# A change to a kernel

A Trainium2 kernel in Tile for eight cores. Each change is traced through the code before it is run; then its result is given, and at the end why.

## The inputs

From the reference program:

~~~python
D_MODEL = 1024
BATCH = 1
SEQ = 1024
DEPTH = 1
HEAD_DIM = 64
ATT_HEADS = 8
ATT_WIDTH = ATT_HEADS * HEAD_DIM
RWKV_HEADS = 8
RWKV_WIDTH = RWKV_HEADS * HEAD_DIM
MIX_WIDTH = ATT_WIDTH + RWKV_WIDTH
D_FF = 2816
N_DIRS = 2
DECAY_LORA = 64
ICLR_LORA = 64
GATE_LORA = 128
DILATED_PATTERNS = ((128, 1), (512, 4), (2048, 16))
ROPE_THETA = 10000.0
NORM_EPS = 1e-6
GN_EPS = 64e-5
ATT_IN = 3 * ATT_WIDTH
RWKV_IN = 3 * RWKV_WIDTH + N_DIRS * DECAY_LORA + N_DIRS * ICLR_LORA + GATE_LORA
IN_WIDTH = ATT_IN + RWKV_IN
kernel_name = "hymba_rwkv7_dilated_macaron_block"
_drawn_inputs = setup_float32
def setup_float32(seed: int = 0) -> dict:
    key = jax.random.key(0)
    keys = iter(jax.random.split(key, 40))
    def rnd(shape, scale):
        return scale * jax.random.normal(next(keys), (DEPTH,) + shape, jnp.float32)
    def gain(shape):
        return 1.0 + rnd(shape, 0.05)
    def unif(shape, lo, hi):
        return jax.random.uniform(next(keys), (DEPTH,) + shape, jnp.float32, lo, hi)
    x = jax.random.normal(next(keys), (BATCH, SEQ, D_MODEL), jnp.float32)
    return {
        "x": x,
        "ffn1_pre_g": gain((D_MODEL,)),
        "ffn1_w_gate": rnd((D_MODEL, D_FF), D_MODEL ** -0.5),
        "ffn1_w_up": rnd((D_MODEL, D_FF), D_MODEL ** -0.5),
        "ffn1_w_down": rnd((D_FF, D_MODEL), D_FF ** -0.5),
        "ffn1_post_g": gain((D_MODEL,)),
        "mix_pre_g": gain((D_MODEL,)),
        "w_in": rnd((D_MODEL, IN_WIDTH), D_MODEL ** -0.5),
        "rwkv_mu_prev": unif((RWKV_IN,), 0.0, 0.5),
        "rwkv_mu_next": unif((RWKV_IN,), 0.0, 0.5),
        "rwkv_w0": unif((N_DIRS, RWKV_WIDTH), -4.0, 1.0),
        "rwkv_w2": rnd((N_DIRS, DECAY_LORA, RWKV_WIDTH), 0.5 * DECAY_LORA ** -0.5),
        "rwkv_a0": rnd((N_DIRS, RWKV_WIDTH), 0.3),
        "rwkv_a2": rnd((N_DIRS, ICLR_LORA, RWKV_WIDTH), 0.5 * ICLR_LORA ** -0.5),
        "rwkv_g2": rnd((GATE_LORA, RWKV_WIDTH), GATE_LORA ** -0.5),
        "rwkv_k_k": 0.85 + rnd((RWKV_WIDTH,), 0.05),
        "rwkv_k_a": gain((RWKV_WIDTH,)),
        "rwkv_r_k": rnd((RWKV_HEADS, HEAD_DIM), 0.1),
        "rwkv_lnx_w": gain((RWKV_WIDTH,)),
        "rwkv_lnx_b": rnd((RWKV_WIDTH,), 0.02),
        "attn_out_g": gain((ATT_WIDTH,)),
        "w_out": rnd((MIX_WIDTH, D_MODEL), MIX_WIDTH ** -0.5),
        "mix_post_g": gain((D_MODEL,)),
        "ffn2_pre_g": gain((D_MODEL,)),
        "ffn2_w_gate": rnd((D_MODEL, D_FF), D_MODEL ** -0.5),
        "ffn2_w_up": rnd((D_MODEL, D_FF), D_MODEL ** -0.5),
        "ffn2_w_down": rnd((D_FF, D_MODEL), D_FF ** -0.5),
        "ffn2_post_g": gain((D_MODEL,)),
    }
def setup_float32(seed=0):
    import zlib
    import numpy as np
    out = dict(_drawn_inputs(seed))
    spreads = {}
    factors = {'rwkv_w2': 4.219,
     'rwkv_k_k': 123.809,
     'rwkv_k_a': 2.857,
     'rwkv_lnx_w': 3.8,
     'rwkv_lnx_b': 23.374,
     'ffn2_post_g': 3.939,
     'attn_out_g': 3.042,
     'rwkv_r_k': 4.221}
    for name, (base, spread) in spreads.items():
        noise = np.random.default_rng([zlib.crc32(name.encode()), seed]).standard_normal(out[name].shape)
        drawn = base * np.exp(spread * noise) if base else spread * noise
        out[name] = __import__('jax').numpy.asarray(drawn.astype(out[name].dtype))
    for name, factor in factors.items():
        out[name] = (out[name] * factor).astype(out[name].dtype)
    return out
def setup_inputs():
    return {k: jnp.asarray(v).astype(jnp.bfloat16) for k, v in setup_float32(0).items()}
~~~

## The kernel

This version passes the check below. Parts that the changes do not touch are left out, as marked.

~~~python
import math
import ml_dtypes
import numpy as np
import concourse.bass as bass
from concourse import mybir
from concourse.libnrt import PhysicalAddress, logical_to_physical_core_id
from concourse.replica_groups import get_dma_mask_from_physical
A = mybir.AluOpType
F = mybir.ActivationFunctionType
X = mybir.AxisListType.X
BF = mybir.dt.bfloat16
F32 = mybir.dt.float32
# ... lines 13 to 17 left out
def _route(arm, src, dst):
    base = arm.logical - arm.logical % 8
# ... lines 20 to 42 left out
def _consts():
# ... lines 44 to 53 left out
    i64 = (s == t).astype(float)
# ... lines 55 to 66 left out
    parts = dict(ident=ident, sel_r=sel_r, sel_k=sel_k, i64=i64,
                 mm=np.concatenate([-lt, le], 1), mn=np.concatenate([lt, le], 1), mx=-gt,
# ... lines 69 to 75 left out
def kernel(tc, ins, outs):
    nc = tc.nc
    PE, V, ACT, G, SP = nc.tensor, nc.vector, nc.scalar, nc.gpsimd, nc.sync
# ... lines 79 to 84 left out
    with ExitStack() as top:
# ... lines 86 to 100 left out
        def C(k):
            a, b = off[k]
            return con[:, a:b] if b <= EARLY else con2[:, a - EARLY:b - EARLY]
# ... lines 104 to 117 left out
        class Ordered:
            def __init__(self, eng):
                self.eng, self.last = eng, None
            def __getattr__(self, name):
                fn = getattr(self.eng, name)
# ... lines 123 to 155 left out
        def transpose_in(xn, gb, psum, tag):
            hT = []
            for i in range(2):
# ... lines 159 to 162 left out
                d_ = V.tensor_tensor(t[:], pt[:], gb[:, 4 * i:4 * i + 4].unsqueeze(2).broadcast_to([128, 4, 128]), A.mult)
                hT.append(t)
                evac = d_
            return (lambda k: hT[k // 4][:, k % 4, :]), evac
        def postnorm(pf, gq, src, scale, dst):
# ... lines 168 to 175 left out
            def fin(keep, then):
                for i in range(2):
                    d_ = V.scalar_tensor_tensor(keep[:, HH[i]], pg[i][:], r[:], src[:, HH[i]], A.mult, A.add)
# ... lines 179 to 197 left out
        lnw, lnb, ago = (cp.tile([128, 64], BF, name=n_) for n_ in ("lnw", "lnb", "ago"))
# ... lines 199 to 226 left out
        def load(o_, i_, n=2):
            d_ = SP.dma_start(out=o_, in_=i_)
            for _ in range(min(n, len(small))):
                a_, b_ = small.pop(0)
                SP.dma_start(out=a_, in_=b_)
            return d_
        def load_wi(a_, b_, g=None):
# ... lines 234 to 244 left out
        while small:
            a_, b_ = small.pop(0)
# ... lines 247 to 250 left out
        with tc.psum_pool(name="f1a", bufs=1) as pfp, tc.psum_pool(name="f1b", bufs=3) as ps:
# ... lines 252 to 264 left out
            for j in range(2):
                ss = sp.tile([128, 1], F32, name="ss1", bufs=2)
                junk = wp1.tile([128, D], BF, name="junk1", bufs=2)
                ACT.activation(junk[:], xs2[:, j, :], F.Square, scale=1.0 / 32, accum_out=ss[:])
                V.tensor_scalar(ss[:], ss[:], 1e-6, None, A.add)
                r = sp.tile([128, 1], F32, name="rs_r", bufs=2)
                G.tensor_tensor(r[:], ss[:], mhalf[:, 0:1], A.pow)
                V.tensor_scalar(rdf[:, j], C("ident"), r[:], None, A.mult)
            aT = wp1.tile([128, 11, 256], BF, name="aT1")
            gus = []
            for i, (f0, nf) in enumerate(F1):
                for j in range(nf):
# ... lines 277 to 281 left out
                    gus.append((f0 + j, gu))
                    if f0 + j == 1:
                        pr = pfp.tile([128, 256], F32, name="pr")
                        PE.matmul(pr[:], onf[:], rdf[:], start=True, stop=True)
                        V.tensor_copy(rbc[:].rearrange("p a b -> p (a b)"), pr[:])
                    if f0 + j < 1:
                        continue
                    for c, gu in gus:
                        gn = wp1.tile([128, 2, 256], F32, name="gn", bufs=2)
                        V.tensor_tensor(gn[:], gu[:], rbc[:].rearrange("p a b -> p (a b)").unsqueeze(1).broadcast_to([128, 2, 256]), A.mult)
                        sl = wp1.tile([128, 256], BF, name="sl", bufs=2)
                        ACT.activation(sl[:], gn[:, 0], F.Silu)
# ... lines 294 to 300 left out
            with tc.collective(replica_groups=GRP, shared_outs=[f_[:] for f_ in fall], sems=2, stream="pair") as cc:
                for hh in range(2):
                    down(1, hh)
                    if hh == 0:
                        ACT.activation(fmine[hh][:], pf2[1][hh][:], F.Copy)
# ... lines 306 to 313 left out
                g1 = G.tensor_copy(sp.tile([1, 1], BF, name="gate_b")[:], fmine[1][0:1, 0:1])
            for hh in range(2):
                down(0, hh, False)
            for hh in range(2):
                PE.matmul(pf2[0][hh][:], C("ident"), fall[hh][:], start=False, stop=True)
# ... lines 319 to 324 left out
            ACT.activation(pcol[:], pcp[:], F.Copy)
            ACT.activation(pcb[:], pcp[:], F.Copy)
            G.tensor_tensor(cen[:, 0:3], pcol[:, 0:3], pcol[:, 3:6], A.add)
            G.tensor_tensor(cen[:, 3:5], pcol[:, 6:10:2], pcol[:, 7:10:2], A.add)
            G.tensor_scalar(cen[:], cen[:], -1.0, 1.0, A.mult, A.add)
            a0c, kkc, kac = (pcol[:, i:i + 1] for i in range(10, 13))
            omka = cp.tile([128, 1], F32, name="omka")
            G.tensor_scalar(omka[:], kac, -1.0, 1.0, A.mult, A.add)
# ... lines 333 to 337 left out
        ex = exs.enter_context(tc.sbuf_pool(name="ex", bufs=1, reuse_waits="tile"))
        ex2s = ExitStack()
        ex2 = ex2s.enter_context(tc.sbuf_pool(name="ex2", bufs=1, reuse_waits="tile"))
# ... lines 341 to 348 left out
        G.memset(lm[:], 0.0)
        qT, kT = ex.tile([64, 1024], BF, name="qT"), ex.tile([64, 1024], BF, name="kT")
        G.memset(mineA[:, :, 192:196], 1.0)
        HF = [slice(0, 64), slice(64, 128)]
        v3 = lambda ap: ap.rearrange("p (a b) -> p a b", b=128)
        c16 = lambda ap: ap.rearrange("p (c t) -> p c t", t=64)
        cs = lambda c: slice(64 * c, 64 * c + 64)
        hs = lambda h: slice(512 * h, 512 * h + 512)
        bc = lambda k, n: C(k).unsqueeze(1).broadcast_to([128, n, off[k][1] - off[k][0]])
        def E(name, shape=(128, 1024), dt=BF):
            pool = ex if name in ("dv", "zv", "sgd", "prod", "AR", "be", "ka", "DC") else ex2
            return pool.tile(list(shape), dt, name=name, tag=dict(tmp="th").get(name, name))
        oPE, oV, oACT, oG = (Ordered(e_) for e_ in (nc.tensor, nc.vector, nc.scalar, nc.gpsimd))
        with tc.psum_pool(name="zps", bufs=7) as zp, tc.psum_pool(name="zpt", bufs=1) as zpt:
            hT, evac = transpose_in(hb, gpm, zp, "zt")
            rz = rstd_of(sumsq([t[:] for t in hb]))
            ACT.activation(dum[:], rz[0:1, :], F.Sigmoid)
            keep(h1, evac)
# ... lines 367 to 374 left out
            ACT.activation(lt_[:], zt[:, 0:384], F.Copy, scale=rz[:])
# ... lines 376 to 378 left out
            def zout(o, dst, on_act, behind=None, zt=None):
                zt = zcols(o, 512, behind) if zt is None else zt
                z3 = zt[:].rearrange("p (c d) -> p c d", d=64)
                if on_act:
                    ACT.activation(dst, z3, F.Copy, scale=rz[:])
# ... lines 384 to 387 left out
            for l in range(3):
                zt_i = PE.transpose(zl[:, l, :], lt_[:, 128 * l:128 * l + 128], C("ident"))
            for l in range(3):
                ACT.activation(lm[:, l, 1:129], zl[:, l, :], F.Copy, scale=cen[:, l:l + 1])
            for l in range(3):
                V.scalar_tensor_tensor(lm[:, l, 2:130], zl[:, l, :], pcol[:, l:l + 1], lm[:, l, 2:130], A.mult, A.add)
                V.scalar_tensor_tensor(lm[:, l, 0:128], zl[:, l, :], pcol[:, 3 + l:4 + l], lm[:, l, 0:128], A.mult, A.add)
            with tc.collective(replica_groups=GRP, shared_outs=[everyR[:], lall[:], everyA[:]], sems=3) as cc:
                r1, r2, r3 = cc.sems
                cc.remote_dma_broadcast_einops(lall[:].rearrange("p r l f -> p r (l f)"), lm[:].rearrange("p l f -> p (l f)"),
                                               remote_sem=r2, repeat="R p f -> S p R f")
                for j, o in ((2, 2560), (1, 2048)):
                    zout(o, mineR[:, :, 64 * j:64 * j + 64], True, zt_i)
                cc.remote_dma_broadcast_einops(everyR[:], mineR[:], remote_sem=r1, rearrange="R p S f -> S p R f")
# ... lines 402 to 404 left out
                for j, (rk, v_) in enumerate(((pcol[:, 6:7], pcol[0:64, 8:9]), (pcol[:, 7:8], pcol[0:64, 9:10]), (cen[:, 3:4], cen[0:64, 4:5]))):
                    V.tensor_scalar(dkr[:, 0, j], C("sel_k"), rk, None, A.mult)
                    V.tensor_scalar(dkr[:, 1, j], C("sel_r"), rk, None, A.mult)
                    V.tensor_scalar(dv[:, j], C("i64")[0:64], v_, None, A.mult)
# ... lines 409 to 411 left out
                ZU = lambda shape=(128, 512), dt=F32: zp.tile(list(shape), dt, name="zt")
                tc.no_sync_barrier()
                PE, V, ACT, G = oPE, oV, oACT, oG
                V.tensor_tensor(lall[:, 1:8, :, 1], lall[:, 1:8, :, 1], lall[:, 0:7, :, 129], A.add)
                V.tensor_tensor(lall[:, 0:7, :, 128], lall[:, 0:7, :, 128], lall[:, 1:8, :, 0], A.add)
                th, sgd, sgw, aa = E("th"), E("sgd"), E("sgw", (128, 8, 128)), E("aa")
                zrk, zv = E("zrk", (128, 1026)), E("zv", (64, 1026))
                for t in (zrk, zv):
                    G.memset(t[:, 0:1], 0.0)
                    G.memset(t[:, 1025:1026], 0.0)
                pls = []
                ACT.activation(v3(th[:]), lall[:, :, 0, 1:129], F.Tanh)
                for hh in range(2):
                    pl = ZU()
                    PE.matmul(pl[:], wbd[:, 1, :], lall[:, 4 * hh:4 * hh + 4, 1, 1:129], start=True, stop=True)
                    pls.append(pl)
                ACT.activation(aa[:, hs(0)], pls[0][:], F.Sigmoid, bias=a0c)
                for hh in range(2):
                    pl = ZU((128, 4, 128))
                    PE.matmul(pl[:], on1[:], w0r[:].unsqueeze(1).broadcast_to([1, 4, 128]), start=True, stop=False)
                    for i in range(4):
                        PE.matmul(pl[:, i, :], th[:, 512 * hh + 128 * i:512 * hh + 128 * i + 128], wbd[:, 0, :], start=False, stop=(i == 3))
                    ACT.activation(sgw[:, 4 * hh:4 * hh + 4, :], pl[:], F.Sigmoid)
                    if hh == 0:
                        pt = ZU((128, 1024), BF)
                        for i in range(8):
                            PE.transpose(pt[:, 128 * i:128 * i + 128], everyR[:, i, 0:128], C("ident"))
                        V.tensor_copy(zrk[:, 1:1025], pt[:])
                ACT.activation(aa[:, hs(1)], pls[1][:], F.Sigmoid, bias=a0c)
                ACT.activation(v3(sgd[:]), lall[:, :, 2, 1:129], F.Sigmoid)
                pv = zpt.tile([64, 1024], BF, name="zl")
                for i in range(8):
                    PE.transpose(pv[:, 128 * i:128 * i + 128], everyR[:, i, 128:192], C("ident"))
                K2, R2, sqk, kx = E("K2"), E("R2"), E("sqk"), E("kx")
                def taps(u, hh):
                    pk = ZU()
                    for i, j in ((0, 0), (2, 1), (1, 2)):
                        a_ = 512 * hh + (0, 2, 1)[j]
                        PE.matmul(pk[:], dkr[:, u, j], zrk[:, a_:a_ + 512], start=(j == 0), stop=(j == 2))
# ... lines 451 to 453 left out
                AR = E("AR", (128, 16, 2, 64))
                be, ka, prod = E("be"), E("ka"), E("prod")
                pks = [taps(0, hh) for hh in range(2)]
                for hh in range(2):
                    V.tensor_copy(K2[:, hs(hh)], pks[hh][:])
                    ACT.activation(sqk[:, hs(hh)], K2[:, hs(hh)], F.Square, scale=kkc)
                G.tensor_scalar(tmp[:], aa[:], kac, omka[:], A.mult, A.add)
# ... lines 461 to 466 left out
                ssm, rdg = E("ssm", (128, 8), F32), E("rdg", (128, 8, 128))
                V.tensor_scalar(ssm[:], pss[:], 1e-24, None, A.max)
                for hh in range(2):
                    q4 = slice(4 * hh, 4 * hh + 4)
                    G.tensor_tensor(ssm[:, q4], ssm[:, q4], mhalf[:, q4], A.pow)
                V.tensor_tensor(kd[:], K2[:], tmp[:], A.mult)
                pd = []
                for q in range(4):
                    pl = ZU((128, 2, 2, 128))
                    for i in range(2):
                        for dd in range(2):
                            PE.matmul(pl[HF[dd], i].rearrange("p a b -> p (a b)"), sgw[:, 2 * q + i, HF[dd]], C("u%d" % dd), start=True, stop=True)
                    ACT.activation(v3(EX[:])[:, 2 * q:2 * q + 2], pl[:, :, 1], F.Exp, scale=-CW)
                    pd.append(pl)
                for q, pl in enumerate(pd):
                    ACT.activation(v3(EI[:])[:, 2 * q:2 * q + 2], pl[:, :, 0], F.Exp, scale=-CW)
                    ACT.activation(v3(Ei[:])[:, 2 * q:2 * q + 2], pl[:, :, 0], F.Exp, scale=CW)
                rinv = []
                for hh in range(2):
                    pk = taps(1, hh)
                    q4 = slice(4 * hh, 4 * hh + 4)
                    V.tensor_tensor(rdg[:, q4], bc("ident", 4), ssm[:, q4].unsqueeze(2).broadcast_to([128, 4, 128]), A.mult)
                    if hh:
                        V.tensor_tensor(ka[:, hs(0)], kd[:, hs(0)], Ei[:, hs(0)], A.mult)
                    V.tensor_copy(R2[:, hs(hh)], pk[:])
                    pl = ZU()
                    PE.matmul(pl[:], on128[:], rdg[:, q4, :], start=True, stop=True)
                    rinv.append(pl)
                zpart(zk, 512, range(4, 8))
                zout(512, mineA[:, :, 64:128], True, zt=zk)
                DC = E("DC", (128, 16), F32)
                c8 = [slice(0, 8), slice(8, 16)]
                for hh in range(2):
                    h_, c_ = hs(hh), c8[hh]
                    V.tensor_tensor(kk[:, h_], kx[:, h_], rinv[hh][:], A.mult)
                    V.tensor_tensor(kka[:, h_], kk[:, h_], aa[:, h_], A.mult)
# ... lines 503 to 511 stand in the diff
                G.tensor_copy(DC[64:128], c16(EI[64:128])[:, ::-1, 0])
                trig = gate(cc.last_trigger)
                PE, V, ACT, G = nc.tensor, nc.vector, nc.scalar, nc.gpsimd
                cc.wait_inc(r3, 16, acquire=[everyA[:]])
        ex2s.close()
        wins.close()
        pre = top.enter_context(tc.sbuf_pool(name="pre", bufs=1, side="right", reuse_waits="tile"))
        G2 = [(0, 4), (4, 4), (8, 4), (12, 4), (16, 6)]
        s2g = ins["ffn2_w_gate"][0].rearrange("(k p) n -> p k n", p=128)
        s2u = ins["ffn2_w_up"][0].rearrange("(k p) n -> p k n", p=128)
        s2d = ins["ffn2_w_down"][0].rearrange("(c p) n -> p c n", p=128)
        gqm, gq2 = grow("mix_post_g", pool=pre), grow("ffn2_post_g", pool=pre)
        wo = pre.tile([128, 8, D], BF, name="wo_t")
        for s_ in range(2):
            d_ = SP.dma_start(out=wo[64 * s_:64 * s_ + 64], in_=ins["w_out"][0][512 * s_:512 * s_ + 512, :].rearrange(
                "(c d) n -> d c n", d=64))
            after(d_, trig)
        w2 = []
        def load_gu(i, pool, trig):
            f0, nf = G2[i]
            t = pool.tile([128, 2, 8, nf * 128], BF, name=f"w2gu{i}")
            for u, sr in enumerate((s2g, s2u)):
                after(SP.dma_start(out=t[:, u], in_=sr[:, :, f0 * 128:(f0 + nf) * 128]), trig)
            w2.append(t)
        NPRE = 3
        for i in range(NPRE):
            load_gu(i, pre, trig)
        PE, V, ACT, G = oPE, oV, oACT, oG
        with ExitStack() as mx:
# ... lines 541 to 567 stand in the diff
                            fn(pw[HF[dd], c, :], HF[dd], 15 - k if rev and dd else k)
                    evac(pw, slice(b * nb, (b + 1) * nb))
            o_b = off["bias"][0] - EARLY
            mq, nmq = B("mq", (128, 2, 8), F32), B("nmq", (128, 8), F32)
            srow, prow, pT = {}, {}, {}
            max_todo = [(a_, b_) for a_ in range(8) for b_ in range(2)]
            def att_max(n):
                for _ in range(n):
                    qt, hh = max_todo.pop(0)
                    if hh == 0:
                        srow[qt] = bp.tile([128, 1024], F32, name=f"s{qt}", tag="s", bufs=2)
                    s_ps = PA()
                    PE.matmul(s_ps[:], qT[:, 128 * qt:128 * qt + 128], kT[:, hs(hh)], start=True, stop=True)
                    y0 = o_b + 896 - 128 * qt + 512 * hh
                    V.tensor_tensor_reduce(srow[qt][:, hs(hh)], s_ps[:], con2[:, y0:y0 + 512], 1.0,
                                           mq[:, 0, qt:qt + 1] if hh else -1e30, A.add, A.max, mq[:, hh, qt:qt + 1])
                    if hh:
                        G.tensor_scalar(nmq[:, qt:qt + 1], mq[:, 1, qt:qt + 1], -0.125 / KAPPA, None, A.mult)
            def att_exp(qt):
                prow[qt] = bp.tile([128, 1024], BF, name=f"p{qt}", tag="p", bufs=2)
                ACT.activation(prow[qt][:], srow[qt][:], F.Exp, bias=nmq[:, qt:qt + 1], scale=0.125 / KAPPA)
            def att_tr(qt, alloc, on_act=True):
                pt = alloc((128, 1024), BF)
                for kt in range(8):
                    PE.transpose(pt[:, 128 * kt:128 * kt + 128], prow[qt][:, 128 * kt:128 * kt + 128], C("ident"))
                pT[qt] = bp.tile([128, 1024], BF, name=f"pT{qt}", tag="pT", bufs=2)
                if on_act:
                    ACT.activation(pT[qt][:], pt[:], F.Copy)
                else:
                    V.tensor_copy(pT[qt][:], pt[:])
            qk4 = everyA[:, :, 0:128].rearrange("p r (u f) -> p r u f", f=32)
            t1, t2 = B("t1"), B("t2")
            t24 = t2[:].rearrange("p (r u f) -> p r u f", u=4, f=32)
            sn4 = C("sin").rearrange("p (r u f) -> p r u f", u=4, f=32)
            for e in range(2):
                G.tensor_tensor(t24[:, :, e::2, :], qk4[:, :, 1 - e::2, :], sn4[:, :, e::2, :], A.mult)
            G.tensor_tensor(v3(t1[:]), everyA[:, :, 0:128], v3(C("cos")), A.mult)
            def turn(u):
                dst = (qT, kT)[u]
                pt = PA((64, 1024), BF)
                for i in range(8):
                    PE.transpose(pt[:, 128 * i:128 * i + 128], t1[:, 128 * i + 64 * u:128 * i + 64 * u + 64], C("ident"))
                V.tensor_copy(dst[:], pt[:])
# ... lines 611 to 622 stand in the diff
                    for dd in range(2):
                        for j in range(3):
                            o = 64 * (8 * b + c) + (0, 2, 1)[j]
                            mm(pw[HF[dd], c, :], zv[:, o:o + 64], dv[:, j], j == 0, j == 2)
                ACT.activation(Vt[:, 8 * b:8 * b + 8], pw[:], F.Copy)
            def tok(src, dst, dve):
                pw = PA((128, 16, 64), BF)
                for c in range(16):
                    for dd in range(2):
                        PE.transpose(pw[HF[dd], c, :], src(HF[dd], c), C("i64")[HF[dd]])
                if dve:
                    V.tensor_scalar(dst, pw[:], dve, None, A.mult)
                else:
                    ACT.activation(dst, pw[:], F.Copy)
            f_az = lambda: tok(lambda p, c: AR[p, c, 0, :], AZ[:, :, 0, :], -1.0)
            f_bt = lambda: tok(lambda p, c: be[p, cs(c)], Bt[:], 1.0)
            f_kt = lambda: tok(lambda p, c: ka[p, cs(c)], Kt[:], 0)
            f8 = lambda ap: ap.unsqueeze(1).broadcast_to([128, 8, 64])
            gate, bon = B("gate", (128, 8, 64)), B("bon", (128, 8), F32)
            base, lg = B("base", (128, 8, 64), F32), B("lg", (128, 8, 64), F32)
            def f_gate():
                pg_ = PA((128, 8, 64))
                for i in range(8):
                    PE.matmul(pg_[:, i, :], sgd[:, 128 * i:128 * i + 128], g2s[:], start=True, stop=True)
                ACT.activation(gate[:], pg_[:], F.Copy)
                pb_ = PA((128, 8))
                for i in range(8):
                    PE.matmul(pb_[:, i:i + 1], prod[:, 128 * i:128 * i + 128], pcb[:, 13:14], start=True, stop=True)
                V.tensor_scalar(bon[:], pb_[:], 0.5, None, A.mult)
                for e in range(2):
                    p = HF[e]
                    G.tensor_tensor(base[p], Vt[p, e::2], bon[p].unsqueeze(2).broadcast_to([64, 8, 64]), A.mult)
# ... lines 655 to 751 stand in the diff
                    mm(o, C("i64")[p], AR[p, c, 1, :], True, False)
                    mm(o, WU[p, c, 0, :], MT[p, c, 64:128], False, True)
                each(gf, 64, lambda pw, s_: ACT.activation(GT[:, s_, :], pw[:], F.Copy), [b], PA)
            Sa, Sc = B("Sa", (128, 16, 64)), B("Sc", (128, 16, 64))
            pis.close()
            pcp = mxs.enter_context(tc.psum_pool(name="pcp", bufs=1))
            ptp = mxs.enter_context(tc.psum_pool(name="ptp", bufs=2))
            py = mxs.enter_context(tc.psum_pool(name="py", bufs=1))
            PTP = lambda shape=(128, 512), dt=F32: ptp.tile(list(shape), dt, name="ptp", tag="ptp")
            Yp = [py.tile([128, 4, 64], F32, name=f"Yp{i}") for i in range(2)]
            def yout(c):
                j = c // 2
                pos = (0, j - 2) if 2 <= j < 6 else (1, j if j < 2 else j - 4)
                o = Yp[pos[0]][64 * (c % 2):64 * (c % 2) + 64, pos[1], :]
                mm(o, NT[:, c, 64:128], Vt[:, c, :], True, False)
                mm(o, MT[:, c, 64:128], WU[:, c, 1, :], False, False)
                if c in (0, 15):
                    mm(o, GT[HF[c == 0], c, :], Sa[HF[c == 0], 15, :], False, True)
                else:
                    mm(o, GT[:, c, :], Sc[:, c, :], False, True)
            def spread(n):
                if n < 15:
                    G.tensor_copy(Sc[0:64, n, :], Sa[0:64, n, :])
                    G.tensor_copy(Sc[64:128, 15 - n, :], Sa[64:128, n, :])
            ymine = B("ymine", (128, 8, 128))
            Ys, ysq, st = B("Ys", (128, 8, 64), F32), B("ysq", (128, 8, 64), F32), B("st", (128, 4, 8), F32)
            oa, osq = B("oa", (128, 8, 64), F32), B("osq", (128, 8, 64), F32)
            rd, st2 = B("rd", (128, 8), F32), B("st2", (128, 2, 8), F32)
            b4 = lambda ap: ap.unsqueeze(2).broadcast_to([128, 4, 64])
            def group_norm(g):
                yp = Yp[g]
                q4 = slice(4 * g, 4 * g + 4)
                s0, s1, s2, s3 = (st[:, i, q4] for i in range(4))
                ys, yq = Ys[:, q4], ysq[:, q4]
                if g == 0:
                    pick, ys_, b4_ = (lambda t: t[:, 2:6]), ys, b4(s2)
                else:
                    x2 = lambda ap: ap.rearrange("p (x a) d -> p x a d", a=2)
                    pick, ys_, b4_ = (lambda t: x2(t)[:, 0::3]), x2(ys), x2(b4(s2))
                yield lambda: (ACT.activation(yq, yp[:], F.Square, scale=0.125), V.tensor_reduce(s0, yp[:], X, A.add))
                yield lambda: (V.tensor_scalar(s0, s0, 1.0 / 64, None, A.mult), V.tensor_reduce(s1, yq, X, A.add))
# ... lines 793 to 801 stand in the diff
                if j == 0:
                    pos_[b] = py.tile([128, 4, 65], F32, name=f"po{b}", tag="po")
                for kt in range(8):
                    PE.matmul(pos_[b][:, j, :], pT[qt][:, 128 * kt:128 * kt + 128], everyA[:, kt, 128:193], start=(kt == 0), stop=(kt == 7))
            def att_tail(b):
                q4 = slice(4 * b, 4 * b + 4)
                s0, s1 = st2[:, 0, q4], st2[:, 1, q4]
                po = pos_[b]
                yield lambda: (V.reciprocal(rd[:, q4], po[:, :, 64]), V.tensor_tensor(oa[:, q4], po[:, :, 0:64], b4(rd[:, q4]), A.mult))
# ... lines 811 to 859 stand in the diff
                for l_ in (last, small_ops):
                    if l_:
                        l_.pop(0)()
            with tc.collective(replica_groups=GRP, shared_outs=[yall[:]], sems=1) as cc:
                (r1,) = cc.sems
                cc.remote_dma_broadcast_einops(yall[:], ymine[:], remote_sem=r1, rearrange="R p S f -> S p R f")
                trig = cc.last_trigger
                cc.wait_inc(r1, 16, acquire=[yall[:]])
        PE, V, ACT, G = nc.tensor, nc.vector, nc.scalar, nc.gpsimd
        exs.close()
        with tc.sbuf_pool(name="wp2", bufs=1, reuse_waits="tile") as wp2:
            for i in range(NPRE, len(G2)):
# ... lines 872 to 877 left out
            with tc.psum_pool(name="ops", bufs=1) as op:
                yT = []
                for i in range(2):
                    pt = op.tile([128, 4, 128], BF, name=f"pty{i}")
                    for c in range(4):
                        PE.transpose(pt[:, c, :], yall[:, 4 * i + c, :], C("ident"))
# ... lines 884 to 886 left out
                    else:
                        ACT.activation(t[:], pt[:], F.Copy)
                    yT.append(t)
# ... lines 890 to 895 left out
            with tc.psum_pool(name="f2a", bufs=1) as pfp, tc.psum_pool(name="f2b", bufs=4) as ps:
                hT, evac = transpose_in(hb, gp2, ps, "gu")
                r = rstd_of(sumsq([t[:] for t in hb]))
                ACT.activation(dum[:], r[0:1, :], F.Silu)
                keep(h2, evac)
                rdf = wp2.tile([128, 128], F32, name="rdf")
                V.tensor_scalar(rdf[:], C("ident"), r[:], None, A.mult)
                rbc = wp2.tile([128, 128], F32, name="rbc")
                aT = wp2.tile([128, 22, 128], BF, name="aT2")
                for i, (f0, nf) in enumerate(G2):
                    for j in range(0, nf, 2):
# ... lines 907 to 912 left out
                        if i + j == 0:
                            pr = ps.tile([128, 128], F32, name="pr", tag="gu")
                            PE.matmul(pr[:], onf[:], rdf[:], start=True, stop=True)
                            V.tensor_copy(rbc[:], pr[:])
                        gn = wp2.tile([128, 2, 2, 128], F32, name="gn", bufs=2)
                        V.tensor_tensor(gn[:], gu[:], rbc[:].unsqueeze(1).unsqueeze(1).broadcast_to([128, 2, 2, 128]), A.mult)
                        sl = wp2.tile([128, 2, 128], BF, name="sl2", bufs=2)
                        ACT.activation(sl[:], gn[:, 0], F.Silu)
                        G.tensor_tensor(aT[:, f0 + j:f0 + j + 2, :], sl[:], gn[:, 1], A.mult)
# ... lines 922 to 927 left out
        with tc.sbuf_pool(name="fin", bufs=1) as fp:
# ... lines 929 to 939 left out
~~~

## The check

Each version is built for the chip and then run in the instruction-level simulator with its race detector on. The run must end, and the outputs must be finite and agree with the reference within bounds. A version can fail by a data race, a semaphore race, a deadlock, NaN or inf, wrong values, a read of memory that it has not written, or a refusal by the build. The simulator fills memory that was never written with NaN and refuses most reads of bytes that still belong to an earlier tile. Tile gives a tile its slot at its first write; tiles of one tag take their slots in the order in which the code first writes them, while other ready work may be reordered; a deadlock over slots is found when the kernel is built.

## Change 1, to the kernel above

~~~diff
--- before.py
+++ after.py
@@ -503,9 +503,9 @@
                     V.tensor_tensor(AR[:, c_, 0, :], c16(kk[:])[:, c_], c16(EX[:])[:, c_], A.mult)
                     V.tensor_tensor(be[:, h_], kka[:, h_], Ei[:, h_], A.mult)
                     V.tensor_tensor(AR[:, c_, 1, :], c16(R2[:])[:, c_], c16(EI[:])[:, c_], A.mult)
+                ACT.activation(zv[:, 1:1025], pv[:], F.Copy)
                 zout(1024, mineA[:, :, 128:192], True)
                 V.tensor_tensor(ka[:, hs(1)], kd[:, hs(1)], Ei[:, hs(1)], A.mult)
-                ACT.activation(zv[:, 1:1025], pv[:], F.Copy)
                 cc.remote_dma_broadcast_einops(everyA[:], mineA[:], remote_sem=r3, rearrange="R p S f -> S p R f")
                 G.tensor_tensor(prod[:], R2[:], kd[:], A.mult)
                 G.tensor_copy(DC[0:64], c16(EI[0:64])[:, :, 63])
@@ -541,27 +541,26 @@
             bp = mx.enter_context(tc.sbuf_pool(name="bp", bufs=1, reuse_waits="tile"))
             pa = mx.enter_context(tc.psum_pool(name="pa", bufs=2))
             pis = ExitStack()
-            pu = pis.enter_context(tc.psum_pool(name="pu", bufs=3))
-            pi = pis.enter_context(tc.psum_pool(name="pi", bufs=3))
+            px = pis.enter_context(tc.psum_pool(name="px", bufs=2))
+            pyr = pis.enter_context(tc.psum_pool(name="pyr", bufs=2))
             TAG = dict(
-                       lg="t2", osq="t1", WU="Nr", base="Xb", ysq="Kt", Ys="t3", oa="Y",  rdg="f", prod="f", aa="g",
-                       X0="X", X1="X", X2="X", X3="X", X4="X", X5="X", Y1="Y", Y2="Y", Y3="Y", Y4="Y",
-                       Rc="R", R1="R", R2i="R", R3="R", R4="R", R5="R")
+                       lg="t2", osq="t1", WU="Nr", base="Xb", ysq="Kt", Ys="t3", oa="Bt", rdg="f", prod="f", aa="g",
+                       X0="X", X1="X", X2="X", X3="X", X4="X", X5="X")
             def B(name, shape=(128, 1024), dt=BF):
                 t = TAG.get(name, name)
-                return bp.tile(list(shape), dt, name=name, tag=t, bufs=2 if t in "XYR" else 1)
-            def U(shape=(128, 512), dt=F32):
-                return pu.tile(list(shape), dt, name="u", tag="u")
+                return bp.tile(list(shape), dt, name=name, tag=t, bufs=2 if t in ("X", "YR", "Tt") else 1)
             def PA(shape=(128, 512), dt=F32):
                 return pa.tile(list(shape), dt, name="pa", tag="pa")
-            def PI(shape=(128, 512), dt=F32):
-                return pi.tile(list(shape), dt, name="pi", tag="pi")
+            def PX(shape=(128, 512), dt=F32):
+                return px.tile(list(shape), dt, name="px", tag="px")
+            def PYR(shape):
+                assert tuple(shape[1:]) == (8, 128)
+                return pyr.tile([128, 8, 128], F32, name="pyr", tag="pyr")
             def mm(o, l, r, start=True, stop=True):
                 PE.matmul(o, l, r, start=start, stop=stop)
-            def each(fn, per, evac, only=None, alloc=None, rev=False):
-                nb = 512 // per
+            def each(fn, per, evac, only=None, alloc=None, rev=False, nb=8):
                 for b in range(16 // nb) if only is None else only:
-                    pw = (alloc or U)((128, nb, per))
+                    pw = alloc((128, nb, per))
                     for c in range(nb):
                         for dd in range(2):
                             k = b * nb + c
@@ -611,12 +610,12 @@
             fl = lambda ap: ap.rearrange("p u t -> p (u t)")
             MT, NT, Nr = B("MT", (128, 16, 128)), B("NT", (128, 16, 128)), B("Nr", (128, 16, 128))
             Vt, AZ, Bt, Kt = B("Vt", (128, 16, 64)), B("AZ", (128, 16, 2, 64)), B("Bt", (128, 16, 64)), B("Kt", (128, 16, 64))
-            Xn, Rc = B("X0", (128, 16, 64)), B("Rc", (128, 16, 64))
+            Xn = B("X0", (128, 16, 64))
             def evn(pw, s_):
                 ACT.activation(Nr[:, s_, :], pw[:], F.Copy)
                 G.tensor_tensor(NT[:, s_, :], Nr[:, s_, :], bc("mn", 4), A.mult)
             def f_n(b):
-                each(lambda o, p, c: mm(o, ka[p, cs(c)], fl(AR[p, c])), 128, evn, [b], PA)
+                each(lambda o, p, c: mm(o, ka[p, cs(c)], fl(AR[p, c])), 128, evn, [b], PA, False, 4)
             def f_v(b):
                 pw = PA((128, 8, 64))
                 for c in range(8):
@@ -655,97 +654,107 @@
                 G.tensor_tensor(base[:], base[:], f8(lnb[:]), A.add)
                 G.tensor_tensor(base[:], base[:], gate[:], A.mult)
                 G.tensor_tensor(lg[:], gate[:], f8(lnw[:]), A.mult)
-            nop = lambda: None
-            XL, YL, RL = [Xn], [None], [Rc]
-            UP = (U, PI)
+            X_, YR = {0: Xn}, {}
+            def YRt(i):
+                if i not in YR:
+                    YR[i] = bp.tile([128, 16, 2, 64], BF, name=f"YR{i}", tag="YR", bufs=2)
+                return YR[i]
             def f_mt(b):
                 each(lambda o, p, c: mm(o, be[p, cs(c)], fl(AR[p, c])), 128,
-                     lambda pw, s_: V.tensor_tensor(MT[:, s_, :], pw[:], bc("mm", 4), A.mult), [b], UP[b // 2])
+                     lambda pw, s_: V.tensor_tensor(MT[:, s_, :], pw[:], bc("mm", 8), A.mult), [b], PYR)
             def f_x0(b):
                 each(lambda o, p, c: mm(o, AR[p, c, 0, :], be[p, cs(c)]), 64,
-                     lambda pw, s_: V.tensor_tensor(Xn[:, s_, :], pw[:], bc("mx", 8), A.mult), [b], UP[b])
-            Yap = lambda i, p, c: YL[i][p, c, :] if i else MT[p, c, 0:64]
+                     lambda pw, s_: V.tensor_tensor(Xn[:, s_, :], pw[:], bc("mx", 8), A.mult), [b], PX)
+                c_ = slice(8 * b, 8 * b + 8)
+                V.tensor_tensor(YRt(1)[:, c_, 1, :], MT[:, c_, 0:64], bc("i64", 8), A.add)
+            def radd(i, s_, pr):
+                V.tensor_tensor(YRt(i + 1)[:, s_, 1, :], pr, YR[i][:, s_, 1, :], A.add)
             def f_xy(i, b):
-                if b == 0:
-                    XL.append(B(f"X{i}", (128, 16, 64)))
-                    if i < 5:
-                        YL.append(B(f"Y{i}", (128, 16, 64)))
-                each(lambda o, p, c: mm(o, Yap(i - 1, p, c), XL[i - 1][p, c, :]), 64,
-                     lambda pw, s_: ACT.activation(XL[i][:, s_, :], pw[:], F.Copy), [b], UP[b])
-                if i < 5:
-                    each(lambda o, p, c: mm(o, XL[i - 1][p, c, :], Yap(i - 1, p, c)), 64,
-                         lambda pw, s_: ACT.activation(YL[i][:, s_, :], pw[:], F.Copy), [b], UP[b])
+                if i not in X_:
+                    X_[i] = B(f"X{i}", (128, 16, 64))
+                Yp_ = (lambda p, c: MT[p, c, 0:64]) if i == 1 else (lambda p, c: YR[i - 1][p, c, 0, :])
+                each(lambda o, p, c: mm(o, Yp_(p, c), X_[i - 1][p, c, :]), 64,
+                     lambda pw, s_: ACT.activation(X_[i][:, s_, :], pw[:], F.Copy), [b], PX)
+                if i == 1:
+                    each(lambda o, p, c: mm(o[:, 0:64], X_[0][p, c, :], MT[p, c, 0:64]), 128,
+                         lambda pw, s_: ACT.activation(YRt(1)[:, s_, 0, :], pw[:, :, 0:64], F.Copy), [b], PYR)
+                elif i < 5:
+                    def ev(pw, s_):
+                        ACT.activation(YRt(i)[:, s_, 0, :], pw[:, :, 0:64], F.Copy)
+                        radd(i - 1, s_, pw[:, :, 64:128])
+                    each(lambda o, p, c: mm(o, X_[i - 1][p, c, :], fl(YR[i - 1][p, c])), 128, ev, [b], PYR)
+                else:
+                    f_r(4, b)
             def f_r(i, b):
-                if b == 0:
-                    RL.append(B("R2i" if i == 2 else f"R{i}", (128, 16, 64)))
-                each(lambda o, p, c: mm(o, XL[i][p, c, :], RL[i - 1][p, c, :]), 64,
-                     lambda pw, s_: V.tensor_tensor(RL[i][:, s_, :], pw[:], RL[i - 1][:, s_, :], A.add), [b], UP[b])
+                each(lambda o, p, c: mm(o[:, 0:64], X_[i][p, c, :], YR[i][p, c, 1, :]), 128,
+                     lambda pw, s_: radd(i, s_, pw[:, :, 0:64]), [b], PYR)
             mxs, mx = mx, att_max
             def f_az1(b):
                 each(lambda o, p, c: mm(o, NT[p, c, 0:64], Vt[p, c, :]), 64,
-                     lambda pw, s_: ACT.activation(AZ[:, s_, 1, :], pw[:], F.Copy, scale=-1.0), [b], UP[b])
-            for h in range(2):
-                f_mt(2 * h)
-                f_mt(2 * h + 1)
-                f_n(2 * h)
-                f_n(2 * h + 1)
-                f_x0(h)
+                     lambda pw, s_: ACT.activation(AZ[:, s_, 1, :], pw[:], F.Copy, scale=-1.0), [b], PX)
+            WU = B("WU", (128, 16, 2, 64))
+            def f_wu(b):
+                def ev(pw, s_):
+                    for k in range(2):
+                        a_ = s_.start + 4 * k
+                        o = WU[:, a_:a_ + 4].rearrange("p c u t -> p c (u t)")
+                        if k:
+                            V.tensor_copy(o, pw[:, 4:8])
+                        else:
+                            ACT.activation(o, pw[:, 0:4], F.Copy)
+                each(lambda o, p, c: mm(o, YR[6][p, c, 1, :], fl(AZ[p, c])), 128, ev, [b], PYR)
             f_v(0)
-            for h in range(2):
-                c_ = slice(8 * h, 8 * h + 8)
-                V.tensor_tensor(Rc[:, c_], MT[:, c_, 0:64], bc("i64", 8), A.add)
+            f_mt(0)
+            f_x0(0)
+            f_n(0)
+            f_n(1)
+            f_mt(1)
+            f_x0(1)
+            f_v(1)
             f_xy(1, 0)
-            f_v(1)
+            f_n(2)
+            f_n(3)
+            f_xy(2, 0)
             f_xy(1, 1)
-            f_xy(2, 0)
-            f_r(1, 0)
+            f_gate()
+            f_xy(3, 0)
             f_xy(2, 1)
-            f_r(1, 1)
             V.tensor_tensor(t1[:], t1[:], t2[:], A.add)
-            f_xy(3, 0)
-            f_r(2, 0)
             turn(0)
-            f_xy(3, 1)
-            f_r(2, 1)
             turn(1)
             f_xy(4, 0)
-            f_r(3, 0)
+            f_xy(3, 1)
             f_az()
+            mx(1)
+            f_xy(5, 0)
             f_xy(4, 1)
-            f_r(3, 1)
             f_bt()
-            f_xy(5, 0)
-            f_r(4, 0)
-            f_xy(5, 1)
-            f_r(4, 1)
+            mx(1)
             f_az1(0)
             f_r(5, 0)
+            f_xy(5, 1)
             f_az1(1)
+            mx(1)
+            f_kt()
+            f_wu(0)
             f_r(5, 1)
-            f_kt()
-            WU = B("WU", (128, 16, 2, 64))
-            def wu_evac(pw, s_):
-                o = WU[:, s_].rearrange("p c u t -> p c (u t)")
-                if (s_.start // 4) % 2:
-                    V.tensor_copy(o, pw[:])
-                else:
-                    ACT.activation(o, pw[:], F.Copy)
-            for b in range(4):
-                each(lambda o, p, c: mm(o, RL[5][p, c, :], fl(AZ[p, c])), 128, wu_evac, [b], UP[b // 2])
-            mx(2)
+            mx(1)
+            f_wu(1)
+            mx(1)
             PT, Q = B("PT", (128, 16, 64)), B("Q", (128, 16, 64), F32)
-            def pf_(o, p, c):
-                mm(o, C("i64")[p], C("i64")[p], True, False)
-                mm(o, WU[p, c, 0, :], Bt[p, c, :], False, True)
             def qf(o, p, c):
                 mm(o, Kt[p, c, :], Vt[p, c, :], True, False)
                 mm(o, Bt[p, c, :], WU[p, c, 1, :], False, True)
-            for b in range(2):
-                each(pf_, 64, lambda pw, s_: ACT.activation(PT[:, s_, :], pw[:], F.Copy), [b], U, True)
+            def f_pt(b, alloc):
+                each(lambda o, p, c: mm(o, WU[p, c, 0, :], Bt[p, c, :]), 64,
+                     lambda pw, s_: ACT.activation(PT[:, s_, :], pw[:], F.Copy), [b], alloc, True)
+            def f_q(b, alloc):
                 each(qf, 64, lambda pw, s_: V.tensor_tensor(Q[:, s_, :], pw[:], DC[:, s_].unsqueeze(2).broadcast_to([128, 8, 64]), A.mult),
-                     [b], PI, True)
-            mx(2)
+                     [b], alloc, True)
+            f_q(0, PX)
+            f_pt(0, PX)
             att_exp(0)
+            att_exp(1)
             GT = B("GT", (128, 16, 64))
             def f_gt(b):
                 def gf(o, p, c):
@@ -793,9 +802,10 @@
                 yield lambda: (V.tensor_tensor(s3, s0, s0, A.mult), V.tensor_tensor(s1, s1, s3, A.subtract),
                                V.tensor_scalar(s1, s1, 0.0, 64e-5, A.max, A.add), G.tensor_tensor(s2, s1, mhalf[:, q4], A.pow))
                 yield lambda: V.tensor_tensor(ys, yp[:], b4(s0), A.subtract)
-                yield lambda: V.tensor_tensor(ys_, ys_, pick(lg[:]), A.mult)
-                yield lambda: V.tensor_tensor(ys_, ys_, b4_, A.mult)
-                yield lambda: V.tensor_tensor(pick(ymine[:, :, 64:128]), ys_, pick(base[:]), A.add)
+                W = V if g else G
+                yield lambda: W.tensor_tensor(ys_, ys_, pick(lg[:]), A.mult)
+                yield lambda: W.tensor_tensor(ys_, ys_, b4_, A.mult)
+                yield lambda: W.tensor_tensor(pick(ymine[:, :, 64:128]), ys_, pick(base[:]), A.add)
             pos_ = {}
             def att_pv(qt):
                 b, j = divmod(qt, 4)
@@ -811,49 +821,42 @@
                 yield lambda: ACT.activation(osq[:, q4], oa[:, q4], F.Square)
                 yield lambda: V.tensor_reduce(s0, osq[:, q4], X, A.add)
                 yield lambda: (V.tensor_scalar(s0, s0, 1.0 / 64, 1e-6, A.mult, A.add), G.tensor_tensor(s1, s0, mhalf[:, q4], A.pow))
-                yield lambda: V.tensor_tensor(oa[:, q4], oa[:, q4], ago[:].unsqueeze(1).broadcast_to([128, 4, 64]), A.mult)
-                yield lambda: V.tensor_tensor(ymine[:, q4, 0:64], oa[:, q4], b4(s1), A.mult)
+                W = V if b else G
+                yield lambda: W.tensor_tensor(oa[:, q4], oa[:, q4], ago[:].unsqueeze(1).broadcast_to([128, 4, 64]), A.mult)
+                yield lambda: W.tensor_tensor(ymine[:, q4, 0:64], oa[:, q4], b4(s1), A.mult)
             small_ops = []
+            T_ = lambda k, *a: lambda: att_tr(k, PTP, *a)
+            E_ = lambda k: lambda: att_exp(k)
+            P_ = lambda k: lambda: att_pv(k)
+            M_ = lambda: mx(1)
+            plan = {0: [M_, T_(0)], 1: [M_, E_(2), lambda: f_q(1, PA)], 2: [M_, T_(1), P_(0), lambda: f_pt(1, PA)], 3: [M_, E_(3), P_(1)],
+                    4: [M_, T_(2), lambda: f_gt(0)], 5: [M_, E_(4), P_(2)], 6: [M_, T_(3), lambda: f_gt(1)], 7: [M_, E_(5), P_(3)],
+                    8: [M_, T_(4)], 9: [M_, E_(6)], 10: [M_, T_(5), P_(4)], 11: [E_(7), P_(5)], 12: [T_(6)], 13: [T_(7, False), P_(6)], 14: [P_(7)]}
             V.tensor_copy(Sa[:, 1, :], Q[:, 0, :])
-            att_tr(0, PTP)
-            att_exp(1)
             for i in range(15):
                 if i:
+                    Tt = B("Tt", (128, 64), F32)
+                    V.scalar_tensor_tensor(Tt[:], Sa[:, i, :], DC[:, i:i + 1], Q[:, i, :], A.mult, A.add)
+                    spread(i)
                     pc = pcp.tile([128, 64], F32, name="pc", tag="pc")
                     for p in HF:
                         mm(pc[p, :], PT[p, i, :], Sa[p, i, :])
-                    V.scalar_tensor_tensor(Sa[:, i + 1, :], pc[:], DC[:, i:i + 1], Q[:, i, :], A.mult, A.add)
-                spread(i + 1)
-                k = i // 2
-                if i % 2 == 0:
-                    if i < 12:
-                        mx(1)
-                    if k < 7:
-                        att_tr(k + 1, PTP, i < 12)
-                else:
-                    if i < 12:
-                        mx(1)
-                        att_exp(k + 2)
-                    if k < 7:
-                        if k == 0:
-                            att_pv(0)
-                        att_pv(k + 1)
-                if i in (1, 2):
-                    f_gt(i - 1)
-                if i == 3:
-                    f_gate()
-                if i == 6:
+                    V.scalar_tensor_tensor(Sa[:, i + 1, :], pc[:], DC[:, i:i + 1], Tt[:], A.mult, A.add)
+                for f in plan[i]:
+                    f()
+                if i == 8:
                     small_ops += att_tail(0)
-                if i >= 7:
-                    yout(i + 1 if i < 14 else 15)
-                    yout(14 - i)
-                if i == 11:
+                if i >= 8:
+                    yout(i if i < 14 else 14)
+                    yout(15 - i)
+                if i == 12:
                     small_ops += group_norm(0)
-                if i == 13:
-                    small_ops += att_tail(1)
                 for _ in range(3 if i > 11 else 2):
                     if small_ops:
                         small_ops.pop(0)()
+            yout(15)
+            yout(0)
+            small_ops += att_tail(1)
             warm(PA, Sa[:, 8:16, :], 16)
             last = list(group_norm(1))
             while small_ops or last:
~~~

### Trace

1. The diff, in order.
- The `zv` copy from `pv` moves ahead of `zout(1024, ...)`, on ACT.
- `pu`/`pi` (3+3 banks) become `px` (2 tiles of one bank) and `pyr` (2 tiles `[128, 8, 128]` F32).
- Tags `Y` and `R` go. `YR` has two slots, `oa` moves to tag `Bt`, `Tt` is new, and `each` gets `nb=8`.
- `Rc` is dropped, and `f_n` passes `nb=4`.
- The inverse chain uses `YR[i][..., 0, :]` and `YR[i][..., 1, :]`. `f_wu`, `f_q` and `f_pt` are new, the identity leaves `PT`, and the call order of all stages changes.
- Tails use G for half 0.
- The recurrence adds `Tt`, and `plan` drives attention work.

2. `zv` move. `pv` is filled by eight transposes well above, and the halo columns 0 and 1025 are memset on G. Readers come in `f_v`. The same ACT instruction only comes earlier, so it closes.

3. PSUM. A `pyr` tile is 8*128*4 = 4096 B, two banks, so `pyr` takes 4, `px` 2 and `pa` 2: 8 banks exactly. After `pis.close()`: `pcp` 1, `ptp` 2, `Yp0`, `Yp1`, `po` 3, `pa` 2, again 8. In `pyr`, chunk c starts at 512*c bytes; c=3 ends at 2048, so no matmul crosses a bank. Each matmul there is a lone start/stop, so clearing bits elsewhere in the bank costs nothing. G never gets a PSUM operand in the tails: `ys_`, `lg`, `base`, `oa` and `ago` are SBUF tiles.

4. SBUF. `YR` is 2 x 4096 B = 8192. The removed `Y` and `R` were 2 x 2048 each, also 8192. `Tt` adds 2 x 256 B. `oa` is 8*64*4 = 2048 B, equal to `Bt`. Growth is small.

5. Algebra. `f_x0` sets YR1[1] = MT + I = R0. `f_xy(2)` multiplies X1 with YR1, giving Y2 and X1ᵀR0, and `radd(1)` stores R1 in YR2[1]. `f_xy(3)` gives R2 in YR3, `f_xy(4)` R3 in YR4, `f_xy(5)` calls `f_r(4)` for R4 in YR5, and `f_r(5)` puts R5 in YR6, which `f_wu` reads. The old chain ended at R5 too. In the recurrence, old `(I+P)S*DC + Q` equals new `P S*DC + (S*DC + Q)`. The values agree.

6. Attention counts. `mx(1)` appears five times before the loop and `M_` in plan 0 to 10, eleven times: 16, the length of `max_todo`. `E_(2)` at i=1 has 7 done and needs 6; `E_(5)` at i=7 has 13 and needs 12; `E_(7)` at i=11 has 16. `prow` slot reuse: `E_(2)` follows `T_(0)`, and `E_(7)` follows `T_(5)`. `po` for half 1 is written at i=10, after the tail's first op at i=8.

7. `yout` at i=8 takes 8 and 7, at i=11 takes 11 and 4, so chunks 4 to 11 stand before `group_norm(0)` at i=12. At i=14 it takes 14 and 1, then 15 and 0 after the loop. For chunk 8, `Sc[0:64, 8]` comes from `spread(8)` and `Sc[64:128, 8]` from `spread(7)`. Covered.

8. Slots written ahead of an old tile's last reader: `srow`. Two slots; `srow[2]` is first written by the fifth `mx(1)`, yet `att_exp(0)`, reader of `srow[0]`, is traced afterwards. Can ACT get there while V stands? V's share of `f_wu(1)` precedes the fifth reduce. PE then runs `f_q(0)` and `f_pt(0)` in the two `px` slots, both last held by `f_az1` results that ACT evacuated. ACT copies `PT` and reaches `att_exp(0)`; its `nmq` comes from the second `mx`. V is then released. No cycle.

9. `lg` shares one-slot tag `t2`. `f_gate` writes `lg` on G before `V.tensor_tensor(t1[:], t1[:], t2[:], A.add)` is traced. V's ops up to that add need nothing from G behind `lg`, so by itself this resolves.

10. Tag `X`, two slots. `f_xy(2, 0)` writes X2 on ACT, over X0, while `f_xy(1, 1)` still has to read X0 on PE. Its `px` and `pyr` slots were vacated by `f_xy(1, 0)` evacuations earlier on ACT, so PE passes on and X0 is released. This too resolves.

11. Tag `YR`, two slots: YR1 and YR2 hold them after `f_xy(2, 0)`. Next come, in code order, `f_xy(3, 0)` and then `f_xy(2, 1)`. The first creates YR3 through `ACT.activation(YRt(i)[:, s_, 0, :], pw[:, :, 0:64], F.Copy)` with i=3, needing YR1's slot. Who still uses YR1? `f_xy(2, 1)`: its matmuls take `fl(YR[1][p, c])` for chunks 8 to 15, and `radd(1, ...)` executes `V.tensor_tensor(YRt(2)[:, s_, 1, :], pr, YR[1][:, s_, 1, :], A.add)`. So YR1 is released only after a V instruction of `f_xy(2, 1)`.

12. Can that V instruction run first? V is `oV = Ordered(nc.vector)` here. `f_xy(3, 0)` has already traced `radd(2, ...)` on V, writing YR3[:, 0:8, 1]. With the queue held in trace order, `radd(1)` of half 1 stands behind `radd(2)` of half 0. `radd(2)` needs YR3's slot; the slot needs YR1's release; the release needs `radd(1)` of half 1. The chain closes on itself. Unlike steps 8 to 10, the freeing instruction sits on the same ordered engine behind one that needs the new tile. The body of `Ordered` is largely left out; its name and its `self.last` field indicate a chain on the previous instruction.

13. Did the old order have this? Formerly `f_xy(2, 1)` and `f_r(1, 1)` both stood before `f_xy(3, 0)` and `f_r(2, 0)`, so Y1 and R0 were finished with before Y3 and R2 asked for slots. The change removes that. The pattern repeats: `f_xy(4, 0)` asks for YR2's slot before `f_xy(3, 1)` has done `radd(2)` on YR2's upper chunks.

14. Weighing. Banks, space, algebra, counts and indices hold. The `YR` rotation with two slots forms a cycle over V on every schedule that respects the ordered queue, and slot deadlocks are found when the kernel is built, before any value is computed. The remaining doubt is whether the unseen `Ordered` lines bind V strictly. The expected result is a deadlock over tag `YR` at `f_xy(3, 0)`.

Verdict before the run: it deadlocks (chance of passing: 12 in 100).

### Result

The version deadlocked.

~~~text
concourse.bass_interp.DeadlockException: Deadlock detected!
Tile YR3_1872 (needed by I-1873, InstActivation from kernel.py::124) is waiting for a slot of tag 'YR' of pool 'bp' (bufs=2); all of that tag's slots are held by YR1_1566, YR2_1772.
Tile lg_1478 (needed by I-1835, InstTensorTensor from kernel.py::124) is waiting for a slot of tag 't2' of pool 'bp' (bufs=1); all of that tag's slots are held by t2_1463.
If the tiles on a line above must be live at the same time, raise bufs= for their tag or give some of them another tag.
Core 0, ins I-1874, InstTensorTensor from kernel.py::124 deadlocked waiting for instruction I-1873, InstActivation from kernel.py::124 to complete in instruction I-1874
Core 0, ins I-1892, InstActivation from kernel.py::124 deadlocked waiting for instruction I-1873, InstActivation from kernel.py::124 to start in instruction I-1892
Core 0, ins I-1916, InstMatmult from kernel.py::124 deadlo
~~~

## Trying a fix

Steps 11 and 12 found it: I-1873 is the first write of YR3_1872, refused while YR1_1566 and YR2_1772 fill tag YR, and I-1874 is `radd(2)` behind it. Step 13's YR2 case recurs. lg_1478 only follows: V never reaches the `t1` add. Slots per half cure all.

~~~diff
--- before.py
+++ after.py
@@ -656,8 +656,8 @@
                 G.tensor_tensor(lg[:], gate[:], f8(lnw[:]), A.mult)
             X_, YR = {0: Xn}, {}
-            def YRt(i):
-                if i not in YR:
-                    YR[i] = bp.tile([128, 16, 2, 64], BF, name=f"YR{i}", tag="YR", bufs=2)
-                return YR[i]
+            def YRt(i, b):
+                if (i, b) not in YR:
+                    YR[i, b] = bp.tile([128, 8, 2, 64], BF, name=f"YR{i}_{b}", tag=f"YR{b}", bufs=2)
+                return YR[i, b]
             def f_mt(b):
                 each(lambda o, p, c: mm(o, be[p, cs(c)], fl(AR[p, c])), 128,
@@ -667,26 +667,26 @@
                      lambda pw, s_: V.tensor_tensor(Xn[:, s_, :], pw[:], bc("mx", 8), A.mult), [b], PX)
                 c_ = slice(8 * b, 8 * b + 8)
-                V.tensor_tensor(YRt(1)[:, c_, 1, :], MT[:, c_, 0:64], bc("i64", 8), A.add)
-            def radd(i, s_, pr):
-                V.tensor_tensor(YRt(i + 1)[:, s_, 1, :], pr, YR[i][:, s_, 1, :], A.add)
+                V.tensor_tensor(YRt(1, b)[:, :, 1, :], MT[:, c_, 0:64], bc("i64", 8), A.add)
+            def radd(i, b, pr):
+                V.tensor_tensor(YRt(i + 1, b)[:, :, 1, :], pr, YR[i, b][:, :, 1, :], A.add)
             def f_xy(i, b):
                 if i not in X_:
                     X_[i] = B(f"X{i}", (128, 16, 64))
-                Yp_ = (lambda p, c: MT[p, c, 0:64]) if i == 1 else (lambda p, c: YR[i - 1][p, c, 0, :])
+                Yp_ = (lambda p, c: MT[p, c, 0:64]) if i == 1 else (lambda p, c: YR[i - 1, b][p, c - 8 * b, 0, :])
                 each(lambda o, p, c: mm(o, Yp_(p, c), X_[i - 1][p, c, :]), 64,
                      lambda pw, s_: ACT.activation(X_[i][:, s_, :], pw[:], F.Copy), [b], PX)
                 if i == 1:
                     each(lambda o, p, c: mm(o[:, 0:64], X_[0][p, c, :], MT[p, c, 0:64]), 128,
-                         lambda pw, s_: ACT.activation(YRt(1)[:, s_, 0, :], pw[:, :, 0:64], F.Copy), [b], PYR)
+                         lambda pw, s_: ACT.activation(YRt(1, b)[:, :, 0, :], pw[:, :, 0:64], F.Copy), [b], PYR)
                 elif i < 5:
                     def ev(pw, s_):
-                        ACT.activation(YRt(i)[:, s_, 0, :], pw[:, :, 0:64], F.Copy)
-                        radd(i - 1, s_, pw[:, :, 64:128])
-                    each(lambda o, p, c: mm(o, X_[i - 1][p, c, :], fl(YR[i - 1][p, c])), 128, ev, [b], PYR)
+                        ACT.activation(YRt(i, b)[:, :, 0, :], pw[:, :, 0:64], F.Copy)
+                        radd(i - 1, b, pw[:, :, 64:128])
+                    each(lambda o, p, c: mm(o, X_[i - 1][p, c, :], fl(YR[i - 1, b][p, c - 8 * b])), 128, ev, [b], PYR)
                 else:
                     f_r(4, b)
             def f_r(i, b):
-                each(lambda o, p, c: mm(o[:, 0:64], X_[i][p, c, :], YR[i][p, c, 1, :]), 128,
-                     lambda pw, s_: radd(i, s_, pw[:, :, 0:64]), [b], PYR)
+                each(lambda o, p, c: mm(o[:, 0:64], X_[i][p, c, :], YR[i, b][p, c - 8 * b, 1, :]), 128,
+                     lambda pw, s_: radd(i, b, pw[:, :, 0:64]), [b], PYR)
             mxs, mx = mx, att_max
             def f_az1(b):
@@ -703,5 +703,5 @@
                         else:
                             ACT.activation(o, pw[:, 0:4], F.Copy)
-                each(lambda o, p, c: mm(o, YR[6][p, c, 1, :], fl(AZ[p, c])), 128, ev, [b], PYR)
+                each(lambda o, p, c: mm(o, YR[6, b][p, c - 8 * b, 1, :], fl(AZ[p, c])), 128, ev, [b], PYR)
             f_v(0)
             f_mt(0)
~~~

Each half now rotates through its own two slots of 2048 bytes, still 8192 in all. A new tile follows every reader of the same half's tile two steps back, so no freeing V instruction stands behind it, and `lg` follows once V reaches the add. The call order stays. The risks are a wrong local chunk index, and a second fault hidden later, above all `srow[2]` ahead of `att_exp(0)`; its recount closes. Chance of passing: 82 in 100.

The patched version passed the check.

The run confirms that two slots per half remove the ring over tag `YR`, at step 13's place too, and that `lg` only followed: `f_gate()` still stands before the `t1` add, and the check passes. It was not run on a chip. The patch cures the fault for the check, gives up no overlap or part of the change, and keeps the 8192 bytes. The `X` tag, still shared by both halves, needed no mending.

## Why change 1 failed

The rule comes from the message and the check's text: a full tag's slot frees only after its old tile's last access, so, if no other slot of the tag can come free, that access must not wait for the new tile's first write, whether directly or behind another instruction on a queue kept in order. Here the first write of YR3 is on ACT, `radd(2)` of half 0 on V waits for it, and `radd(1)` of half 1, which reads YR1, stands behind `radd(2)` on V. In the kernel before the change, `f_xy(2, 1)` and `f_r(1, 1)` stood before `f_xy(3, 0)` and `f_r(2, 0)`, which protected these lines.

On a chip. The build stops while the instructions are being ordered, so no program exists and nothing reaches a chip.

The trace in hindsight. The forecast before the first run was right, and steps 11 and 12 decided it. One detail of step 8 is false: the two `px` slots before `f_q(0, PX)` were last held by the first product of `f_xy(5, 1)` and by `f_az1(1)`, not by two `f_az1` results. ACT evacuates both, so the conclusion of that step stands.

Step 12 rested on the left-out body of `Ordered`; the message fits that reading, since I-1892, another ACT activation, waits for I-1873 "to start". Step 9 took `lg` alone as harmless. The patched version bears this out: it keeps `f_gate()` before the `t1` add and passes. The second ring of step 13 was not reached in the failing run; the patched version keeps `f_xy(4, 0)` before `f_xy(3, 1)` but, with tags per half, not the ring. Step 10's reading of tag `X` holds as well, since that tag was left as it was.

To carry over. When two halves of a chain share a tile per step in a tag with two slots and one half is moved a step ahead, check that no access of the tile to be replaced, for either half, waits for the first write of the third tile, directly or behind an instruction that needs that tile on a queue kept in order. An access that stands later in the code but can still run first, as those of tag `X` in step 10 can, does no harm.
